# A change to a kernel

A Trainium2 kernel in raw Bass. Each change is traced through the code before it is run; then its result is given, and at the end why.

## The inputs

From the reference program:

~~~python
D_MODEL = 1024
BATCH = 1
SEQ = 1024
DEPTH = 1
DEC_BATCH = 8
DEC_SEQ = 4
PAST_LEN = 8192
PAGE_SIZE = 128
GLA_WIDTH = D_MODEL // 2
S5_WIDTH = D_MODEL - GLA_WIDTH
GLA_HEADS = 4
GLA_DV = GLA_WIDTH // GLA_HEADS
GLA_DK = GLA_DV // 2
GLA_RANK = 16
GLA_TAU = 16.0
GLA_CHUNK = 64
S5_GROUP_CH = 16
S5_GROUPS = S5_WIDTH // S5_GROUP_CH
S5_STATE = 64
PEER_KEYS = 128
PEER_EXPERTS = PEER_KEYS * PEER_KEYS
PEER_HEADS = 8
PEER_DQ = 256
PEER_TOPK = 16
PEER_BLOCK = 128
EPS = 1e-6
SPLIT_SIZES = (GLA_HEADS * GLA_DK, GLA_HEADS * GLA_DK, GLA_WIDTH, GLA_WIDTH, GLA_RANK, S5_WIDTH)
IN_COLS = sum(SPLIT_SIZES)
SPLIT_POINTS = tuple(int(v) for v in np.cumsum(SPLIT_SIZES)[:-1])
kernel_name = 'hymba_gla_s5_peer_step'
_drawn_inputs = setup_inputs
def setup_inputs(seed: int = 0) -> dict:
    key = jax.random.key(seed)
    ks = iter(jax.random.split(key, 40))
    f32 = jnp.float32
    def nrm(shape, scale):
        return scale * jax.random.normal(next(ks), shape, f32)
    Ld = DEPTH
    n_idx = jnp.arange(S5_STATE, dtype=f32)
    return {
        'x_prompt': nrm((BATCH, SEQ, D_MODEL), 1.0),
        'x_sample': nrm((DEC_BATCH, DEC_SEQ, D_MODEL), 1.0),
        'state_gla': nrm((Ld, DEC_BATCH, GLA_HEADS, GLA_DK, GLA_DV), 4.0),
        'state_s5_re': nrm((Ld, DEC_BATCH, S5_GROUPS, S5_STATE), 1.0),
        'state_s5_im': nrm((Ld, DEC_BATCH, S5_GROUPS, S5_STATE), 1.0),
        'norm1': 1.0 + nrm((Ld, D_MODEL), 0.02),
        'w_in': nrm((Ld, D_MODEL, IN_COLS), D_MODEL ** -0.5),
        'w_a2': nrm((Ld, GLA_RANK, GLA_HEADS * GLA_DK), GLA_RANK ** -0.5),
        'b_a2': 2.0 + nrm((Ld, GLA_HEADS * GLA_DK), 0.1),
        'gla_norm': 1.0 + nrm((Ld, GLA_HEADS, GLA_DV), 0.02),
        's5_lam_re': -0.5 + nrm((Ld, S5_GROUPS, S5_STATE), 0.01),
        's5_lam_im': math.pi * n_idx + nrm((Ld, S5_GROUPS, S5_STATE), 0.01),
        's5_log_dt': jax.random.uniform(next(ks), (Ld, S5_GROUPS), f32, math.log(1e-3), math.log(1e-1)),
        's5_b_re': nrm((Ld, S5_GROUPS, S5_STATE, S5_GROUP_CH), (2 * S5_GROUP_CH) ** -0.5),
        's5_b_im': nrm((Ld, S5_GROUPS, S5_STATE, S5_GROUP_CH), (2 * S5_GROUP_CH) ** -0.5),
        's5_c_re': nrm((Ld, S5_GROUPS, S5_GROUP_CH, S5_STATE), (2 * S5_STATE) ** -0.5),
        's5_c_im': nrm((Ld, S5_GROUPS, S5_GROUP_CH, S5_STATE), (2 * S5_STATE) ** -0.5),
        's5_d': nrm((Ld, S5_WIDTH), 1.0),
        'w_glu': nrm((Ld, S5_WIDTH, S5_WIDTH), S5_WIDTH ** -0.5),
        'b_glu': nrm((Ld, S5_WIDTH), 0.02),
        'w_out': nrm((Ld, D_MODEL, D_MODEL), D_MODEL ** -0.5),
        'norm2': 1.0 + nrm((Ld, D_MODEL), 0.02),
        'peer_wq': nrm((Ld, D_MODEL, PEER_HEADS * PEER_DQ), D_MODEL ** -0.5),
        'peer_keys': nrm((Ld, PEER_HEADS, 2, PEER_KEYS, PEER_DQ // 2), (PEER_DQ // 2) ** -0.5),
        'peer_u': nrm((Ld, PEER_EXPERTS, D_MODEL), D_MODEL ** -0.5),
        'peer_v': nrm((Ld, PEER_EXPERTS, D_MODEL), PEER_HEADS ** -0.5),
        'final_norm': 1.0 + nrm((D_MODEL,), 0.02),
    }
def setup_inputs(seed=0):
    import zlib
    import numpy as np
    out = dict(_drawn_inputs(seed))
    spreads = {}
    factors = {'gla_norm': 9.349,
     's5_lam_re': 47.456,
     'b_glu': 73.714,
     'final_norm': 21.918,
     'norm2': 11.021}
    for name, (base, spread) in spreads.items():
        noise = np.random.default_rng([zlib.crc32(name.encode()), seed]).standard_normal(out[name].shape)
        drawn = base * np.exp(spread * noise) if base else spread * noise
        out[name] = __import__('jax').numpy.asarray(drawn.astype(out[name].dtype))
    for name, factor in factors.items():
        out[name] = (out[name] * factor).astype(out[name].dtype)
    return out
~~~

## The kernel

This version passes the check below. Parts that the changes do not touch are left out, as marked.

~~~python
import math
from contextlib import ExitStack
import concourse.bass as bass
from concourse import mybir
ALU = mybir.AluOpType
ACT = mybir.ActivationFunctionType
AX = mybir.AxisListType
F32 = mybir.dt.float32
F32R = mybir.dt.float32r
I32 = mybir.dt.int32
U32 = mybir.dt.uint32
U16 = mybir.dt.uint16
P = 128
D = 1024
# ... lines 15 to 29 left out
NM = SEQ // SC
# ... lines 31 to 34 left out
NK = 128
PH = 8
TOPK = 16
NE = NK * NK
NSEL = PH * TOPK
QC, KC, VC, GTC, AC, UC = 0, 256, 512, 1024, 1536, 1552
def rows(t):
    return P if t < NTP else TS
def to_boundary(ctx, nc, name, taken, side="left", boundary=ALIGN):
    if taken % boundary:
        ctx.enter_context(nc.sbuf_tensor("gap_" + name, [P, (boundary - taken % boundary) // 4], F32, side=side))
# ... lines 46 to 55 left out
        self.sem, self.n = sem, 0
    def up(self, k=1):
# ... lines 58 to 61 left out
class Zones:
    def __init__(self, ctx, nc, sizes):
        self.room = {}
        for name, n in sizes:
            self.room[name] = ctx.enter_context(nc.sbuf_tensor("zone_" + name, [P, n], F32))
# ... lines 67 to 74 left out
class Shapes:
    def __init__(self, ctx, nc):
        def sb(name, shape):
            return ctx.enter_context(nc.sbuf_tensor("sh_" + name, shape, F32))
# ... lines 79 to 111 left out
class Params:
    def __init__(self, ctx, nc):
        def sb(name, shape):
            return ctx.enter_context(nc.sbuf_tensor("s5_" + name, shape, F32))
# ... lines 116 to 121 left out
    def load_rows(self, queue, A, rows, loaded):
        lam, ldt, dd = rows
        for i, n in enumerate(("s5_lam_re", "s5_lam_im")):
            queue.dma_start(lam[:, i], A[n][0].rearrange("(q h) p -> q (h p)", h=2)).then_inc(loaded, 16)
        queue.dma_start(ldt[:], A["s5_log_dt"][0].rearrange("(q h) -> q h", h=2)).then_inc(loaded, 16)
        queue.dma_start(dd[:], A["s5_d"][0].rearrange("(g c) -> g c", c=GCH)).then_inc(loaded, 16)
    def load(self, queue, A):
        for i, n in enumerate(("s5_b_re", "s5_b_im")):
            queue.dma_start(self.bin[:, i], A[n][0].rearrange("(q h) p c -> (h p) q c", h=2)).then_inc(self.loaded, 16)
        for i, n in enumerate(("s5_c_re", "s5_c_im")):
            queue.dma_start(self.cin[:, i], A[n][0].rearrange("(a g) c p -> (g c) a p", a=CA)).then_inc(self.c_loaded, 16)
def norm1(nc, A, tiles, gain, h_t, params, weights):
    with ExitStack() as ctx:
        def sb(name, shape, dt=F32):
            return ctx.enter_context(nc.sbuf_tensor("n1_" + name, shape, dt))
        def sem(name):
            return new_sem(nc, "n1_" + name)
# ... lines 139 to 163 left out
        def _(sp):
            for t in range(NT):
                sp.dma_start(x_sb[t][0:rows(t), :], tiles[t]).then_inc(x_loaded[t], 16)
# ... lines 167 to 169 left out
            for buf, src, loaded in weights:
                sp.dma_start(buf, src).then_inc(loaded, 16)
# ... lines 172 to 227 left out
        def _(dve):
            dve.wait_ge(gain_turned, 1)
            nc.vector.tensor_copy(gain_sb[:], tg[:]).then_inc(gain_ready, 1)
            def mean(t):
                r = rows(t)
                dve.wait_ge(sums, t + 1)
                nc.vector.tensor_scalar(ss[0:r, t:t + 1], ss[0:r, t:t + 1], 1.0 / D, EPS,
                                        ALU.mult, ALU.add).then_inc(minv, 1)
# ... lines 236 to 270 left out
        self.first, self.reader = {}, []
# ... lines 272 to 280 left out
def front(nc, A, O, h_t, params, w, w_loaded, zones, us_nat, shapes, fac, fac_s):
    with ExitStack() as ctx:
        def sb(name, shape, dt=F32):
            return ctx.enter_context(nc.sbuf_tensor("fr_" + name, shape, dt))
        def sem(name):
            return new_sem(nc, "fr_" + name)
# ... lines 287 to 359 left out
        def _(sp):
            sp.dma_start(wa[:], w_dram[:, :, AC:AC + RANK]).then_inc(small_loaded, 16)
            sp.dma_start(wa2[:], A["w_a2"][0]).then_inc(small_loaded, 16)
            sp.dma_start(ba2[:], A["b_a2"][0].rearrange("(c p) -> p c", p=P)).then_inc(small_loaded, 16)
            sp.dma_start(bg[:], A["b_glu"][0].rearrange("(k p) -> p k", p=P)).then_inc(small_loaded, 16)
            for i, n in enumerate(("state_s5_re", "state_s5_im")):
                sp.dma_start(s0_in[:, i, :], A[n][0].rearrange("s (q h) p -> (s q) (h p)", h=2)).then_inc(state_loaded, 16)
# ... lines 367 to 648 left out
        def _(dve):
# ... lines 650 to 682 left out
            nc.vector.tensor_scalar(nrot, ang, 0.15915494309189535, ROUND, ALU.mult, ALU.add).then_inc(step, 1)
# ... lines 684 to 688 left out
            for part in TWO_PI:
                nc.vector.scalar_tensor_tensor(out=ang, in0=nrot, scalar=-part, in1=ang,
                                               op0=ALU.mult, op1=ALU.add).then_inc(step, 1)
# ... lines 692 to 703 left out
            nc.vector.tensor_scalar(q[:, 2, :], a1[:, 0, :], -1.0, None, ALU.add).then_inc(step, 1)
# ... lines 705 to 765 left out
            nc.vector.tensor_tensor(kk[:, :, 0, :], kk[:, :, 0, :], dg, ALU.add).then_inc(kk_ready, 1)
# ... lines 767 to 786 left out
            room = [x.rearrange("p (q m) -> p q m", m=NM) for x in flat]
# ... lines 788 to 798 left out
            nc.vector.tensor_copy(room[0], r8[:].unsqueeze(2).broadcast_to([P, GP, NM])).then_inc(step, 1)
            s.up()
            settle()
            nc.vector.memset(room[0][:, :, 0], 0.0).then_inc(step, 1)
# ... lines 803 to 805 left out
            for i in range(2):
                g = rot[i].rearrange("p q m -> p (q m)")
                nc.vector.tensor_tensor_scan(g, flat[0], g, 0.0, ALU.mult, ALU.add).then_inc(step, 1)
# ... lines 809 to 854 left out
            NCH = SEQ // GC
# ... lines 856 to 863 left out
            for c in range(2):
                nc.vector.tensor_tensor_scan(t1[:, c, :], shapes.keep[:], la_t[:, c, :], 0.0, ALU.mult, ALU.add).then_inc(step, 1)
# ... lines 866 to 883 left out
def gla_out(nc, qk_t, qz, v_sb, g_sb, fac, fac_s, shapes, gla_norm, state_in, state_prompt, state_sample,
            o_b, w_out, x_tiles, x2_tiles, ss2, lead):
    with ExitStack() as ctx:
        def sb(name, shape, dt=F32):
            return ctx.enter_context(nc.sbuf_tensor("gl_" + name, shape, dt))
        def ps(name, shape):
            return ctx.enter_context(nc.psum_tensor("gl_" + name, shape, F32))
        def sem(name):
            return new_sem(nc, "gl_" + name)
# ... lines 893 to 934 left out
        def _(sp):
            sp.dma_start(gn[:], gla_norm).then_inc(gn_loaded, 16)
            for t in range(3):
                sp.dma_start(x[t][0:rows(t)], x_tiles[t]).then_inc(x_loaded[t], 16)
# ... lines 939 to 943 left out
            for t in range(3, NT):
                sp.wait_ge(stored[t % 3], 16 * (t // 3))
                sp.wait_ge(summed, t - 2)
                sp.dma_start(x[t % 3][0:rows(t)], x_tiles[t]).then_inc(x_loaded[t % 3], 16)
# ... lines 948 to 957 left out
        def _(pool):
            for t in range(NT):
                for half in range(2):
                    pool.wait_ge(added[half], t + 1)
                pool.dma_start(x2_tiles[t], x[t % 3][0:rows(t)]).then_inc(stored[t % 3], 16)
# ... lines 963 to 1067 left out
        def _(act):
# ... lines 1069 to 1078 left out
            for t in range(NT):
                r = rows(t)
# ... lines 1081 to 1090 left out
        def _(dve):
# ... lines 1092 to 1101 left out
            def state(t, c):
# ... lines 1103 to 1115 left out
                for p in range(2):
                    ins = nc.vector.scalar_tensor_tensor(out=S[:, p, :], in0=S[:, p, :], scalar=fac[:, 2, p, n:n + 1],
                                                         in1=kvf[:, p, :], op0=ALU.mult, op1=ALU.add)
                ins.then_inc(s_ready, 1)
                dve.wait_ge(s_ready, n + 1)
            def norm(t):
                r = rows(t)
                dve.wait_ge(squared, t + 1)
                nc.vector.tensor_reduce(ssum[0:r], sq[0:r], AX.X, ALU.add).then_inc(local, 1)
                dve.wait_ge(local, ls.up())
                nc.vector.tensor_scalar(ssum[0:r], ssum[0:r], 1.0 / DV, EPS, ALU.mult, ALU.add).then_inc(step, 1)
# ... lines 1127 to 1136 left out
            def store_out(t):
                r = rows(t)
# ... lines 1139 to 1143 left out
            def residual(t, half):
                if t < 0:
                    return
                xs = x[t % 3][0:rows(t), half * W4:(half + 1) * W4]
                dve.wait_ge(mixed[half], t + 1)
                dve.wait_ge(x_loaded[t % 3], 16 * (t // 3 + 1))
                nc.vector.tensor_tensor(xs, mo[half][0:rows(t)], xs, ALU.add).then_inc(added[half], 1)
# ... lines 1151 to 1159 left out
            def new_states(g):
# ... lines 1161 to 1163 left out
                for b in range(2):
                    some = Ss[:, g, 4 * b:4 * b + 4]
                    nc.vector.tensor_tensor(some, some, kvs[b], ALU.add).then_inc(local, 1)
# ... lines 1167 to 1170 left out
            for t in range(NT):
                r = rows(t)
# ... lines 1173 to 1205 left out
NU = 2 * PH
# ... lines 1207 to 1211 left out
FIRSTS = tuple(ORDER[s] * P + (HALF_P if s == NT - 1 else 0) for s in range(NT))
ND = 6
TD = sum(HEIGHTS[:ND])
NSP = 2
TSP = NSP * P + LAST
WB = TD // 2
NB3 = (WB, WB, TSP)
PACKS = ((0, P - HALF_P), (P - HALF_P, TS))
NXS = NSP + len(PACKS)
# ... lines 1221 to 1226 stand in the diff
    return col // NSEL if col < PACK_AT[0] else NSP + int(col >= PACK_AT[1])
def packs():
    for i, (first, n) in enumerate(PACKS):
        for g in range(P // n):
            yield i, slice(g * n, (g + 1) * n), slice(first, first + n)
# ... lines 1232 to 1239 left out
class Lead:
    def __init__(self, ctx, nc, gain, wq):
        self.ctx, self.gain, self.wq = ctx, gain, wq
# ... lines 1243 to 1246 left out
    def place(self, nc):
        to_boundary(self.ctx, nc, "right", 32, "right", 256)
        self.room = self.ctx.enter_context(nc.sbuf_tensor("lead", [P, 3, D], F32, side="right"))
        self.x, self.wide = self.room[:, 0], self.room[:, 1]
        self.raw = self.room[:, 2].rearrange("p (k n) -> p k n", n=P)
    def in_memory(self, engine, t):
        engine.wait_ge(self.stored[t % 3], 16 * (t // 3 + 1))
    def load(self, sp, x2_tiles):
        self.in_memory(sp, ORDER[VISITS[0]])
        sp.dma_start(self.x, x2_tiles[ORDER[VISITS[0]]]).then_inc(self.x_in, 16)
        sp.dma_start(self.wide, self.gain.rearrange("(o d) -> o d", o=1).broadcast_to([P, D])).then_inc(self.wide_in, 16)
        sp.dma_start(self.raw, wq_block(self.wq, 0)).then_inc(self.w_in, 16)
def peer_scores(nc, lead, up, tiles, ss2, wq, keys, h_d, xs, s_sb, keys_room, idx, gate, raw):
    with ExitStack() as ctx:
        def sb(name, shape, dt=F32):
            return ctx.enter_context(nc.sbuf_tensor("pq_" + name, shape, dt))
        def sem(name):
            return new_sem(nc, "pq_" + name)
        HALF = KD // 2
        NX, NHN = 4, 3
        spare = s_sb.rearrange("p t u k -> p t (u k)").rearrange("p t (i d) -> p (t i) d", d=D)
# ... lines 1268 to 1270 left out
        wide = lead.wide
        raws = [lead.raw] + [spare[:, NX + NHN + b].rearrange("p (k n) -> p k n", n=P) for b in range(1, 4)]
        raws += [lead.x.rearrange("p (k n) -> p k n", n=P)]
# ... lines 1274 to 1277 left out
        with ExitStack() as early:
            h_s = early.enter_context(nc.sbuf_tensor("h_s", [P, 2, KD, TSP], F32R, side="right"))
        q_t1 = ctx.enter_context(nc.sbuf_tensor("pq_q_t1", [P, TD], F32, side="right"))
        room = ctx.enter_context(nc.sbuf_tensor("pq_choice", [P, Choice.SIZE], F32, side="right"))
        q_few, q_t = [q_t0[:, TD:T], raw], [q_t0[:, 0:TD], q_t1[:]]
# ... lines 1283 to 1290 left out
        w_loaded, keys_loaded = [lead.w_in] + [sem(f"w_loaded{b}") for b in range(1, 5)], sem("keys_loaded")
# ... lines 1292 to 1298 left out
        choice = Choice(nc, "pq", room, s_sb, None, idx, gate, FIRST_CHOICE)
        block = ctx.enter_context(nc.Block())
        def home(s):
            return (h_d, s * P) if s < ND else ([h_s[:, x] for x in range(2)], (s - ND) * P)
        def normed_rows(i):
            s = VISITS[i]
            if s < ND:
                return hn_sb[i % NHN]
            return xs[:, s - ND, :] if s < NT - 1 else x_pack
# ... lines 1308 to 1317 left out
        def _(sp):
            def load_x(i):
# ... lines 1320 to 1322 left out
                lead.in_memory(sp, ORDER[s])
                if s == NT - 1:
                    lead.in_memory(sp, NTP)
# ... lines 1326 to 1347 left out
            for i, own, source_own in packs():
                if i == 0:
                    sp.wait_ge(normed, VISITS.index(NT - 1) + 1)
                sp.dma_start(xs[own, NSP + i, :], x_pack[source_own]).then_inc(packed, 16)
# ... lines 1352 to 1365 left out
        def _(pe):
# ... lines 1367 to 1386 left out
            def project(b, n):
                at = number(b, n)
                pe.wait_ge(w_lo, b + 1)
                pe.wait_ge(low, 2 * (VISITS.index(NT - 1) + 1) if b < NU else 2 * NT)
                if at >= 3:
                    pe.wait_ge(q_stored, at - 2)
# ... lines 1393 to 1398 left out
            def scores(c, bank, slots):
                for s in slots:
                    q, first = (q_t[c % 2], s * P) if s < ND else (q_few[c % 2], (s - ND) * P)
# ... lines 1402 to 1405 left out
            def score_few(c):
# ... lines 1407 to 1410 left out
                scores(c, pk[:].rearrange("p j n -> p (j n)"), range(ND, NT)).then_inc(few_done, 1)
# ... lines 1412 to 1437 left out
        def _(act):
# ... lines 1439 to 1452 left out
            def keep(b, n):
                c, at = b % NU, number(b, n)
                act.wait_ge(q_done, at + 1)
# ... lines 1456 to 1460 left out
                nc.scalar.activation(out, pq[at % 3][:, 0:WB], ACT.Copy).then_inc(q_stored, 1)
# ... lines 1462 to 1485 left out
        def _(dve):
# ... lines 1487 to 1489 left out
            def norm(i):
                s = VISITS[i]
                r = height(s)
                if i == 0:
                    dve.wait_ge(lead.x_in, 16)
# ... lines 1495 to 1517 left out
            def store_few(c):
# ... lines 1519 to 1521 left out
                nc.vector.tensor_copy(s_sb[:, ND:NT - 1, c, :], pk[:, 0:NSP, :])
                nc.vector.tensor_copy(s_sb[0:LAST, NT - 1, c, :], pk[0:LAST, NSP, :]).then_inc(few_stored, 1)
            def store(c):
                if c == 0:
# ... lines 1526 to 1528 left out
                    nc.vector.memset(s_sb[HALF_P:P, ND - 1], 0.0).then_inc(cleared, 1)
# ... lines 1530 to 1538 left out
            nc.vector.tensor_scalar(mean[:], ss2, 1.0 / D, EPS, ALU.mult, ALU.add).then_inc(meaned, 1)
# ... lines 1540 to 1542 left out
            dve.wait_ge(lead.wide_in, 16)
            for i in range(NT):
# ... lines 1545 to 1547 left out
                if i >= 1:
# ... lines 1549 to 1551 left out
                    if i - 1 in KEYS_AT:
                        if KEYS_AT[i - 1] == 0:
                            for t in range(NT - 3, NT):
                                lead.in_memory(dve, t)
# ... lines 1556 to 1577 left out
class Up:
    NB = 3
    NU_IN = 3
    def __init__(self, ctx, nc, lead, u_d, act_d):
        def sem(name):
            return nc.alloc_semaphore("up_" + name)
        self.nc, self.u_d, self.act_d = nc, u_d, act_d
        self.u_sb = [lead.room[:, b] for b in range(self.NU_IN)]
        self.ident = ctx.enter_context(nc.sbuf_tensor("up_ident", [P, P], F32))
# ... lines 1587 to 1591 left out
    def place(self, ctx, nc, h):
        def sb(name, shape, dt=F32):
            return ctx.enter_context(nc.sbuf_tensor("up_" + name, shape, dt, side="right"))
# ... lines 1595 to 1602 left out
    def load(self, sp, n):
# ... lines 1604 to 1606 left out
        sp.dma_start(self.u_sb[b], self.u_d[n * NK:(n + 1) * NK, :]).then_inc(self.u_in[b], 16)
# ... lines 1608 to 1641 left out
    def gelu(self, act, n, c):
# ... lines 1643 to 1645 left out
        self.nc.scalar.activation(self.a_sb[c][:], self.pa[c][:, 0:WB], ACT.Gelu_apprx_tanh).then_inc(self.a_act, 1)
# ... lines 1647 to 1651 left out
class Rows:
    def __init__(self, ctx, nc, tag, table, idx, first, count, given, more):
        self.nc, self.table, self.idx, self.first, self.count = nc, table, idx, first, count
        self.buf = given + [ctx.enter_context(nc.sbuf_tensor(f"{tag}_row{b}", [P, D], F32))[:] for b in range(more)]
        self.n = len(self.buf)
# ... lines 1657 to 1676 stand in the diff
        out = acc[:, slot_of(col), :]
        self.nc.vector.scalar_tensor_tensor(out=out, in0=self.buf[i % self.n], scalar=w[:, col:col + 1], in1=out,
                                            op0=ALU.mult, op1=ALU.add).then_inc(self.used, 1)
PART = 28
EX_POINT = 20
FIRST_CHOICE = (6, 7)
CHOICE = (8, 0, 1, 2, 3, 4, 5)
# ... lines 1684 to 1686 left out
ROWS_A_TILE = 21
ROWS_TOPK = ROWS_A_TILE * len(CHOICE)
# ... lines 1689 to 1696 left out
class Choice:
    SIZE = 4872
    def __init__(self, nc, tag, room, s_sb, sel_t, idx, gate, order):
        self.nc, self.s_sb, self.sel_t, self.idx, self.gate, self.order = nc, s_sb, sel_t, idx, gate, order
        self.sparse = sum(t >= ND for t in order)
        taken = 0
        def part(n):
            nonlocal taken
            taken += n
            return room[:, taken - n:taken]
        self.w2 = part(NU * NK).rearrange("p (u k) -> p u k", k=NK)
        self.places = part(NSEL * TOPK // 2).bitcast(U16).rearrange("p (m s) -> p m s", m=TOPK)
        self.top = part(PH * 2 * TOPK).rearrange("p (h i k) -> p h i k", i=2, k=TOPK)
        self.ids = part(PH * 2 * TOPK).bitcast(U32).rearrange("p (h i k) -> p h i k", i=2, k=TOPK)
        self.ids_h = part(NSEL).bitcast(U16).rearrange("p (i m h) -> p i m h", i=2, h=PH)
        self.pos_h = part(NSEL).bitcast(U16).rearrange("p (i k h) -> p i k h", i=2, h=PH)
        self.fin = part(NSEL).rearrange("p (h k) -> p h k", k=TOPK)
        self.pos = part(NSEL).bitcast(U32).rearrange("p (h k) -> p h k", k=TOPK)
        self.res = part(3 * NSEL).rearrange("p (i h k) -> p i h k", i=3, k=TOPK)
        self.ex = part(NSEL).rearrange("p (h k) -> p h k", k=TOPK)
        self.idx_s = part(NSEL).bitcast(U32)
        self.gate_s = part(NSEL)
        self.sums = part(PH)
        assert taken == self.SIZE
        def sem(name):
            return new_sem(nc, tag + "_" + name)
# ... lines 1723 to 1739 left out
    def select(self, act, q, pt):
        t = self.order[q]
        act.wait_ge(self.turned, q - self.sparse + 1)
        self.nc.scalar.activation(self.sel_t[:, :, t * P:t * P + height(t)], pt[:, 0:3, 0:height(t)], ACT.Copy
                                  ).then_inc(self.stored, 1)
    def tile(self, dve, q, beside):
# ... lines 1746 to 1754 left out
        sparse = t >= ND
# ... lines 1756 to 1788 left out
        for a0, a1, width, c0 in BLOCKS:
            n = a1 - a0
            did(v.tensor_tensor(cand[:, :, c0:c0 + n * width].rearrange("p h (a b) -> p h a b", b=width),
                                top[:, :, 0, a0:a1].unsqueeze(3).broadcast_to([P, PH, n, width]),
                                top[:, :, 1, 0:width].unsqueeze(2).broadcast_to([P, PH, n, width]), ALU.add))
# ... lines 1794 to 1876 left out
def peer_topk(nc, s_sb, sel_t, u_d, up, xs, idx, gate, raw):
    with ExitStack() as ctx:
        room = ctx.enter_context(nc.sbuf_tensor("tk_choice", [P, Choice.SIZE], F32))
        choice = Choice(nc, "tk", room, s_sb, sel_t, idx, gate, CHOICE)
        rest = s_sb[:, FIRST_CHOICE[0]:FIRST_CHOICE[0] + 2].rearrange("p t u k -> p (t u k)").rearrange("p (b d) -> p b d", d=D)
        rows_u = Rows(ctx, nc, "tr", u_d, idx, 0, ROWS_TOPK, [rest[:, b] for b in range(4)], 0)
# ... lines 1883 to 1889 left out
        def _(pool):
            choice.make_places()
            pool.wait_ge(choice.shaped, 1)
            for i in range(ROWS_TOPK):
                rows_u.fetch(pool, i)
        @block.sync
        def _(sp):
            up.load(sp, 2)
            up.load(sp, 3)
            for n in range(UP_TOPK):
# ... lines 1900 to 1902 left out
                if n == A_TILE + 3:
                    sp.wait_ge(choice.chosen, 1)
                    for i, own, source_own in packs():
                        cols = slice(PACK_AT[i], PACK_AT[i] + PACKS[i][1])
                        sp.dma_start(idx[own, cols], choice.idx_s[source_own, own]).then_inc(packed, 16)
                        sp.dma_start(gate[own, cols], choice.gate_s[source_own, own]).then_inc(packed, 16)
# ... lines 1909 to 1941 left out
        def _(dve):
# ... lines 1943 to 1945 left out
            def beside(q, point):
                for m in range(lows_by(q, point - 1), lows_by(q, point)):
                    up.low(dve, 2 + m // 2, m % 2)
                first = ROWS_A_TILE * q
                for i in range(first + ROWS_A_TILE * point // PART, first + ROWS_A_TILE * (point + 1) // PART):
                    rows_u.dot(dve, i, xs, raw)
# ... lines 1952 to 1955 left out
GE = 4
WCH = 64
NCH = TD // WCH
# ... lines 1959 to 1965 left out
class Lower:
    def __init__(self, ctx, nc, up, v_d, w_d, act_d):
        self.ctx, self.nc, self.v_d, self.w_d, self.act_d = ctx, nc, v_d, w_d, act_d
        self.room = ctx.enter_context(nc.sbuf_tensor("room", [P, NK * WCH], F32, side="right"))
        own = [self.room[:, 0:2 * D], self.room[:, 2 * D:2 * D + 4 * TD], self.room[:, 2 * D + 4 * TD:2 * D + 8 * TD]]
        self.v = [own[0][:, b * D:(b + 1) * D] for b in range(2)]
# ... lines 1972 to 1979 left out
    def place_first(self, nc):
        self.wx = [[self.ctx.enter_context(nc.sbuf_tensor("lo_wx0", [P, 2 * TD], F32R, side="right"))[:]]]
    def place(self, ctx, nc):
        def sb(name, shape):
            return ctx.enter_context(nc.sbuf_tensor("lo_" + name, shape, F32R))[:]
        vx = self.from_up + [[sb(f"vx{n}{x}", [P, D]) for x in "hl"] for n in range(3, 2 * GE)]
        wx = self.wx[0] + [sb(f"wx{n}", [P, 2 * TD]) for n in range(1, 2 * GE)]
        self.vx, self.wx = [vx[0:GE], vx[GE:]], [wx[0:GE], wx[GE:]]
    def tokens(self, wx, s, y):
        if s == ND - 1:
# ... lines 1990 to 2015 left out
    def load_v(self, sp, m):
        sp.dma_start(self.v[m % 2], self.v_d[m * NK:(m + 1) * NK, :]).then_inc(self.v_in[m % 2], 16)
    def load_wa(self, sp, r):
        m = 2 * r
        sp.dma_start(self.w[r % 2], self.w_d[:, :, m:m + 2, :]).then_inc(self.w_in[r % 2], 16)
        sp.dma_start(self.a[r % 2], self.act_d[m:m + 2].rearrange("m j t -> j m t")).then_inc(self.a_in[r % 2], 16)
def groups_at(s):
# ... lines 2023 to 2042 stand in the diff
        wrote_first, wrote_last = sem("wrote_first"), sem("wrote_last")
        block = ctx.enter_context(nc.Block())
        @block.gpsimd
        def _(pool):
# ... lines 2047 to 2053 stand in the diff
                own = slice(piece * NK // PIECES, (piece + 1) * NK // PIECES)
                done = wrote[buffer_of(c)] if c < NCH - 1 else wrote_first if piece == 0 else wrote_last
                sp.dma_start(w_d[:, c, own].rearrange("j i t -> j (i t)"),
                             wb[buffer_of(c)][:, own].rearrange("j i t -> j (i t)")).then_inc(done, 16)
            def all_wrote():
# ... lines 2059 to 2064 stand in the diff
                    up.keep(sp, n, 0)
                    if n + 4 < NK:
                        up.load(sp, n + 4)
                if k == 2 and n < NK - 1:
                    up.keep(sp, n, 1)
# ... lines 2070 to 2080 left out
                if s == STEPS - 6:
                    all_wrote()
                    lower.load_wa(sp, 0)
                    lower.load_v(sp, 0)
                    lower.load_v(sp, 1)
                if s == STEPS - 3:
                    lower.load_wa(sp, 1)
# ... lines 2088 to 2093 stand in the diff
                    dve.wait_ge(made, g - NHB + 1)
                hb = g % NHB
                nc.vector.tensor_tensor(hot_j[:, hb], iota[:].unsqueeze(1).broadcast_to([P, BT, P]),
                                        sel_t[:, 1, g * BT:(g + 1) * BT].unsqueeze(2).broadcast_to([P, BT, P]),
                                        ALU.is_equal)
                for j in range(BT):
                    tok = slice(g * BT + j, g * BT + j + 1)
                    ins = nc.vector.tensor_scalar(hot_i[:, hb, j, :], iota[:], sel_t[:, 0, tok], sel_t[:, 2, tok],
                                                  ALU.is_equal, ALU.mult)
                ins.then_inc(hot, 1)
            for s in range(STEPS + 2):
                if s < STEPS:
                    for g in groups_at(s):
                        one_hots(g)
                n, k = UP_TOPK + (s - 2) // 3, (s - 2) % 3
                if s >= 2 and k == 1 and n + 2 < NK:
                    up.low(dve, n + 2, 0)
# ... lines 2111 to 2117 stand in the diff
        @block.tensor
        def _(pe):
            for s in range(STEPS):
                n, k = UP_TOPK + s // 3, s % 3
                if k == 0:
# ... lines 2123 to 2128 left out
                for g in groups_at(s):
                    pe.wait_ge(hot, g + 1)
                    if g >= 2:
                        pe.wait_ge(stored, g - 1)
                    for j in range(BT):
                        mm = nc.tensor.matmul(pw[g % 2][:, j, :], hot_j[:, g % NHB, j, :], hot_i[:, g % NHB, j, :],
                                              start=True, stop=True)
# ... lines 2136 to 2141 stand in the diff
                    up.gelu(act, n, 0)
                if k == 1 and n + 2 < NK:
                    up.high(act, n + 2, 0)
                    up.high(act, n + 2, 1)
# ... lines 2146 to 2155 left out
            lower.high_v(act, 0)
            act.wait_ge(made, BANKS)
            lower.high_w(act, 0)
NG = NK // GE
OUTS = 2 * ND
OUT_SLOTS = (ND - 1,) + tuple(range(ND - 1))
FIRST_ROW = 12
ROWS_EARLY = 18
FINAL = tuple(range(ND, NT)) + (ND - 1,) + tuple(range(ND - 1))
# ... lines 2165 to 2171 stand in the diff
            return ctx.enter_context(nc.sbuf_tensor("pd_" + name, shape, dt))
        def sem(name):
# ... lines 2174 to 2180 stand in the diff
        gain, sq, x_s = rows_v.buf[0], rows_v.buf[1], rows_v.buf[2][0:LAST]
        fold = [raw[:, i * LAST:(i + 1) * LAST] for i in range(len(PACKS))]
        ss, rinv, rstd = (raw[:, len(PACKS) * LAST + i * NT:len(PACKS) * LAST + (i + 1) * NT] for i in range(3))
        acc_in = [sem(f"acc_in{s}") for s in range(ND)]
        accs_in, accs_zero, half_zero = sem("accs_in"), sem("accs_zero"), sem("half_zero")
# ... lines 2186 to 2189 left out
        active, weighed = sem("active"), sem("weighed")
        block = ctx.enter_context(nc.Block())
        def tile(s):
            if s < ND:
                return acc[0:height(s), s, :]
            return acc_s[:, s - ND, :] if s < NT - 1 else x_s
        @block.sync
        def _(sp):
            def load(m):
                if m % 2 == 0 and m >= 4:
                    sp.wait_ge(w_lo, m - 2)
                    lower.load_wa(sp, m // 2)
                sp.wait_ge(v_lo, m - 1)
                lower.load_v(sp, m)
            def load_acc(s):
                sp.dma_start(tile(s), x2_tiles[s]).then_inc(acc_in[s], 16)
            load(2)
            load_acc(ND - 1)
# ... lines 2208 to 2212 left out
            load_acc(2)
            load(5)
            load_acc(3)
            load_acc(4)
# ... lines 2217 to 2230 stand in the diff
                if s == NT - 1:
                    for (first, n), y in zip(PACKS, y_tiles[s]):
                        sp.dma_start(y, x_s[first:first + n]).then_inc(written, 16)
                else:
# ... lines 2235 to 2237 left out
        def _(pool):
            nc.gpsimd.memset(acc[HALF_P:P, ND - 1, :], 0.0).then_inc(half_zero, 1)
            pool.wait_ge(half_zero, 1)
            nc.gpsimd.memset(acc_s[:, NSP:NXS, :], 0.0).then_inc(accs_zero, 1)
            pool.wait_ge(weighed, 1)
# ... lines 2243 to 2245 left out
            for n, (i, own, source_own) in enumerate(packs()):
                if n >= 1:
                    pool.wait_ge(shaped, n)
                some = fold[i][:, source_own]
# ... lines 2250 to 2260 stand in the diff
                    act.wait_ge(o_done, OUTS * (g - 1))
                lower.high_v(act, m)
                lower.high_w(act, m)
                if m == 1:
                    up.gelu(act, NK - 1, 1)
            def square(i):
                s = FINAL[i]
                if s == ND - 1:
                    act.wait_ge(taken, 4)
# ... lines 2270 to 2276 stand in the diff
                    act.wait_ge(summed, i)
                r = height(s)
                nc.scalar.activation(sq[0:r], tile(s), ACT.Square, accum_out=ss[0:r, i:i + 1]).then_inc(summed, 1)
            def root(i):
# ... lines 2281 to 2287 left out
        def _(dve):
            def add(g, o):
                s, half = OUT_SLOTS[o // 2], o % 2
                out = acc[:, s, half * W4:(half + 1) * W4]
                dve.wait_ge(o_done, OUTS * g + o + 1)
                if g == 0 and half == 0:
                    dve.wait_ge(acc_in[s], 16)
                    if s == ND - 1:
                        dve.wait_ge(half_zero, 1)
                if g >= 1:
                    dve.wait_ge(o_added, OUTS * (g - 1) + o + 1)
                nc.vector.tensor_tensor(out, po[(OUTS * g + o) % NPO][:], out, ALU.add).then_inc(o_added, 1)
            def inverse(i):
                r = height(FINAL[i])
                dve.wait_ge(summed, i + 1)
                nc.vector.tensor_scalar(ss[0:r, i:i + 1], ss[0:r, i:i + 1], 1.0 / D, EPS, ALU.mult, ALU.add).then_inc(meaned, 1)
# ... lines 2304 to 2316 left out
            def take_half():
                for half in range(2):
                    dve.wait_ge(folded, 3 + half)
                    nc.vector.tensor_copy(acc[0:HALF_P, ND - 1, half * W4:(half + 1) * W4], pf[half][0:HALF_P, :]).then_inc(taken, 1)
            for m in range(1, GE):
                lower.multiply(dve, m)
# ... lines 2323 to 2329 stand in the diff
                    m = GE * (g + 1) + o // 3
                    if g == 0:
                        add(g, o)
                    if m < NK:
                        (lower.multiply, lower.low_v, lower.low_w)[o % 3](dve, m)
                    if g >= 1:
                        add(g, o)
# ... lines 2337 to 2343 stand in the diff
                            take_samples()
                        if o == FOLD_AT:
                            take_half()
                        for i in INVERSE_AFTER.get(o, ()):
# ... lines 2348 to 2354 left out
        def _(pe):
            def product(g, o, e):
                s, half = OUT_SLOTS[o // 2], o % 2
                parts = ((0, None), (1, None)) if s == ND - 1 else PARTS
                for x, y in parts:
                    mm = nc.tensor.matmul(po[(OUTS * g + o) % NPO][:], lower.tokens(wx[g % 2][e], s, y),
# ... lines 2361 to 2368 left out
                    if e == GE - 1:
                        mm.then_inc(o_done, 1)
            for g in range(NG):
                pe.wait_ge(v_lo, GE * (g + 1))
# ... lines 2373 to 2379 stand in the diff
                                                  start=(i == 0), stop=(i == len(PACKS) - 1))
                        mm.then_inc(folded, 1)
                for o in range(NPO if g == 0 else 0, OUTS):
                    at = OUTS * g + o
                    if g == NG - 1 and o == FOLD_AT:
                        pe.wait_ge(taken, 2)
                        pe.wait_ge(o_added, OUTS * g + 2)
                        for half in range(2):
                            nc.tensor.matmul(pf[half][0:HALF_P, :], fold[0][:, 0:HALF_P], acc[:, ND - 1, half * W4:(half + 1) * W4],
                                             start=True, stop=True).then_inc(folded, 1)
                    if at >= NPO:
                        pe.wait_ge(o_added, at - NPO + 1)
# ... lines 2392 to 2394 left out
def mixers(nc, A, O, x_tiles, x2_tiles, ss2, lead):
    with ExitStack() as ctx:
        zones = Zones(ctx, nc, OUTER + KEPT)
        shapes = Shapes(ctx, nc)
        fac = ctx.enter_context(nc.sbuf_tensor("fac", [P, 3, 2, SEQ // GC], F32))
        fac_s = ctx.enter_context(nc.sbuf_tensor("fac_s", [P, 2, NSEQ], F32))
        with ExitStack() as c3:
            h_t = c3.enter_context(nc.sbuf_tensor("h_t", [P, KD, T], F32))
            w = [c3.enter_context(nc.sbuf_tensor(f"pj_w{b}", [P, KD, WP], F32)) for b in range(2)]
            w_loaded = [new_sem(nc, f"pj_w_loaded{b}") for b in range(2)]
            params = Params(c3, nc)
            w_dram = A["w_in"][0].rearrange("(k p) c -> p k c", p=P)
            norm1(nc, A, x_tiles, A["norm1"][0], h_t, params,
                  [(w[b][:], w_dram[:, :, PIECES_IN[b]:PIECES_IN[b] + WP], w_loaded[b]) for b in range(2)])
            us_nat = c3.enter_context(nc.sbuf_tensor("us_nat", [TS, W4], F32))
            zones.room.update(Zones(c3, nc, INNER).room)
            front(nc, A, O, h_t, params, w, w_loaded, zones, us_nat, shapes, fac, fac_s)
        lead.place(nc)
        gla_out(nc, zones.view("qk", "c t", c=4, t=T), zones.view("s_all", "h t", h=H, t=T),
                zones.view("v", "s c", s=NT, c=W4), zones.view("g", "s c", s=NT, c=W4), fac, fac_s, shapes,
                A["gla_norm"][0], A["state_gla"][0], O[2][0, 0], O[5][0], zones.view("o_b", "c t", c=4, t=T),
                A["w_out"][0], x_tiles, x2_tiles, ss2, lead)
def build(nc, A, O):
# ... lines 2418 to 2420 left out
    x2_d = nc.dram_tensor("x2_d", [NT * P, D], F32).ap()
    w_d = nc.dram_tensor("w_d", [NK, NCH, NK, WCH], F32).ap()
    act_d = nc.dram_tensor("act_d", [NK, NK, TD], F32).ap()
    x2_tiles = [x2_d[t * P:t * P + rows(t), :] for t in range(NT)]
    u_d, v_d = A["peer_u"][0], A["peer_v"][0]
    with nc.allow_non_contiguous_dma(reason="biases and S5 parameters, a few kilobytes"):
        x2_order = [x2_d[FIRSTS[s]:FIRSTS[s] + height(s), :] for s in range(NT)]
        y_order = [(O[0][0, FIRSTS[s]:FIRSTS[s] + height(s), :],) for s in range(NT - 1)]
        y_order += [(O[0][0, FIRSTS[-1]:SEQ, :], O[1].rearrange("s j d -> (s j) d"))]
        with ExitStack() as ctx:
            ss2 = ctx.enter_context(nc.sbuf_tensor("ss2", [P, NT], F32))
            lead = Lead(ctx, nc, A["norm2"][0], A["peer_wq"][0])
            mixers(nc, A, O, tiles(A["x_prompt"], A["x_sample"]), x2_tiles, ss2[:], lead)
            clear_sems(nc)
            LIVE_SEMS.extend(lead.sems())
            chosen = ctx.enter_context(nc.sbuf_tensor("chosen", [P, 3, COLS], F32))
            idx, gate, raw = chosen[:, 0].bitcast(U32), chosen[:, 1], chosen[:, 2]
            to_boundary(ctx, nc, "left", 64, boundary=256)
            up = Up(ctx, nc, lead, u_d, act_d)
            turns = ExitStack()
            with ExitStack() as c1:
                xs = c1.enter_context(nc.sbuf_tensor("xs", [P, NXS, D], F32))
                h_d = [c1.enter_context(nc.sbuf_tensor(f"h_d{x}", [P, KD, TD], F32R)) for x in "hl"]
                sel_t = c1.enter_context(nc.sbuf_tensor("sel_t", [P, 3, TD], F32))
                with ExitStack() as c2:
                    s_sb = c2.enter_context(nc.sbuf_tensor("s_sb", [P, NT, NU, NK], F32))
                    peer_scores(nc, lead, up, x2_order, ss2[:], A["peer_wq"][0], A["peer_keys"][0], h_d, xs,
                                s_sb[:], sel_t[:], idx, gate, raw)
                    up.place(ctx, nc, h_d)
                    up.place_turns(turns, nc)
# ... lines 2451 to 2460 stand in the diff
        'w_out', 'norm2', 'peer_wq', 'peer_keys', 'peer_u', 'peer_v', 'final_norm']
_OUTS = [(1, SEQ, D), (NSEQ, SLEN, D), (1, 1, H, DK, DV), (1, 1, G, ST), (1, 1, G, ST),
         (1, NSEQ, H, DK, DV), (1, NSEQ, G, ST), (1, NSEQ, G, ST)]
def kernel(**inputs):
    import numpy as _np
# ... lines 2466 to 2477 left out
~~~

## The check

Each version is built for the chip and then run in the instruction-level simulator with its race detector on. The run must end, and the outputs must be finite and agree with the reference within bounds. A version can fail by a data race, a semaphore race, a deadlock, NaN or inf, wrong values, a read of memory that it has not written, or a refusal by the build. The simulator fills memory that was never written with NaN and refuses most reads of bytes that still belong to an earlier tile.

## Change 1, to the kernel above

~~~diff
--- before.py
+++ after.py
@@ -1221,6 +1221,7 @@
 PACKED = sum(P // n for _, n in PACKS)
 PACK_AT = (NSP * NSEL, NSP * NSEL + PACKS[0][1])
 COLS = NSP * NSEL + LAST
+V_EARLY = 36
 def height(s):
     return HEIGHTS[s]
 def slot_of(col):
@@ -1657,20 +1658,23 @@
         self.fetched = [new_sem(nc, f"{tag}_fetched{b}") for b in range(self.n)]
         self.used = new_sem(nc, f"{tag}_used")
     def fetch(self, pool, i):
+        self.fetch_of(pool, i, self.table, self.first + i)
+    def dot(self, dve, i, xs, raw):
+        self.dot_of(dve, i, self.first + i, xs, raw)
+    def add(self, dve, i, w, acc):
+        self.add_of(dve, i, self.first + i, w, acc)
+    def fetch_of(self, pool, i, table, col):
         if i >= self.n:
             pool.wait_ge(self.used, i - self.n + 1)
-        col = self.first + i
-        pool.indirect_dma_start(self.buf[i % self.n], None, self.table,
+        pool.indirect_dma_start(self.buf[i % self.n], None, table,
                                 bass.IndirectOffsetOnAxis(ap=self.idx[:, col:col + 1], axis=0)
                                 ).then_inc(self.fetched[i % self.n], 16)
-    def dot(self, dve, i, xs, raw):
-        col = self.first + i
+    def dot_of(self, dve, i, col, xs, raw):
         row = self.buf[i % self.n]
         dve.wait_ge(self.fetched[i % self.n], 16 * (i // self.n + 1))
         self.nc.vector.tensor_tensor_reduce(row, row, xs[:, slot_of(col), :], 1.0, 0.0, ALU.mult, ALU.add,
                                             raw[:, col:col + 1]).then_inc(self.used, 1)
-    def add(self, dve, i, w, acc):
-        col = self.first + i
+    def add_of(self, dve, i, col, w, acc):
         dve.wait_ge(self.fetched[i % self.n], 16 * (i // self.n + 1))
         if i >= 1:
             dve.wait_ge(self.used, i)
@@ -2023,20 +2027,23 @@
     return range(min(BANKS, BANKS * s // (STEPS - EARLY)), min(BANKS, BANKS * (s + 1) // (STEPS - EARLY)))
 def buffer_of(c):
     return (c + NCH) % 2
-def peer_gates(nc, sel_t, w_d, u_d, up, lead, xs, idx, raw, lower):
+def peer_gates(nc, sel_t, w_d, u_d, v_d, up, lead, xs, x2_first, idx, gate, raw, lower):
     with ExitStack() as ctx:
         def sb(name, shape, dt=F32):
             return ctx.enter_context(nc.sbuf_tensor("pg_" + name, shape, dt))
         def sem(name):
             return new_sem(nc, "pg_" + name)
         BC = WCH // BT
-        NR = COLS - ROWS_TOPK
+        NR = COLS - ROWS_TOPK + V_EARLY
+        def v_before(i):
+            return V_EARLY * i // NR
         iota = sb("iota", [P, P])
         with ExitStack() as hots:
             hot_i, hot_j = (hots.enter_context(nc.sbuf_tensor("pg_hot_" + x, [P, NHB, BT, P], F32, side="right")) for x in "ij")
         lower.place_first(nc)
         wb = [lower.room[:].rearrange("p (i t) -> p i t", t=WCH), sb("wb1", [P, NK, WCH])]
-        rows_u = Rows(ctx, nc, "gr", u_d, idx, ROWS_TOPK, NR, [], 4)
+        rows = Rows(ctx, nc, "gr", u_d, idx, 0, NR, [], 4)
+        active, weighed, acc_in = sem("active"), sem("weighed"), sem("acc_in")
         pw = [ctx.enter_context(nc.psum_tensor(f"pg_pw{b}", [P, BT, P], F32)) for b in range(2)]
         shaped, hot, made, stored = sem("shaped"), sem("hot"), sem("made"), sem("stored")
         wrote = [sem(f"wrote{b}") for b in range(2)]
@@ -2047,7 +2054,11 @@
             nc.gpsimd.iota(iota[:], [[1, P]], base=0, channel_multiplier=0,
                            allow_small_or_imprecise_dtypes=True).then_inc(shaped, 1)
             for i in range(NR):
-                rows_u.fetch(pool, i)
+                n = v_before(i)
+                if v_before(i + 1) > n:
+                    rows.fetch_of(pool, i, v_d, n)
+                else:
+                    rows.fetch_of(pool, i, u_d, ROWS_TOPK + i - n)
         @block.sync
         def _(sp):
             def write(c, piece):
@@ -2059,6 +2070,7 @@
                 for b in range(2):
                     sp.wait_ge(wrote[b], 16 * PIECES * sum(buffer_of(c) == b for c in range(NCH - 1)))
                 sp.wait_ge(wrote_first, 16)
+            sp.dma_start(xs[:, 0, :], x2_first).then_inc(acc_in, 16)
             for s in range(STEPS):
                 n, k = UP_TOPK + s // 3, s % 3
                 if k == 1:
@@ -2088,6 +2100,8 @@
             sp.wait_ge(wrote_last, 16 * (PIECES - 1))
         @block.vector
         def _(dve):
+            dve.wait_ge(active, 1)
+            nc.vector.tensor_tensor(gate[:, 0:NSEL], gate[:, 0:NSEL], raw[:, 0:NSEL], ALU.mult).then_inc(weighed, 1)
             dve.wait_ge(shaped, 1)
             def one_hots(g):
                 if g >= NHB:
@@ -2111,7 +2125,14 @@
                     up.low(dve, n + 2, 1)
                 if s < STEPS:
                     for i in range(NR * s // (STEPS - 2), min(NR, NR * (s + 1) // (STEPS - 2))):
-                        rows_u.dot(dve, i, xs, raw)
+                        n = v_before(i)
+                        if v_before(i + 1) > n:
+                            if n == 0:
+                                dve.wait_ge(weighed, 1)
+                                dve.wait_ge(acc_in, 16)
+                            rows.add_of(dve, i, n, gate, xs)
+                        else:
+                            rows.dot_of(dve, i, ROWS_TOPK + i - n, xs, raw)
             lower.multiply(dve, 0)
             lower.low_v(dve, 0)
             lower.low_w(dve, 0)
@@ -2136,6 +2157,7 @@
                     mm.then_inc(made, 1)
         @block.scalar
         def _(act):
+            nc.scalar.activation(raw[:, 0:NSEL], raw[:, 0:NSEL], ACT.Gelu_apprx_tanh).then_inc(active, 1)
             for s in range(STEPS):
                 n, k = UP_TOPK + s // 3, s % 3
                 if k == 0:
@@ -2165,7 +2187,7 @@
 FOLD_AT = 3
 INVERSE_AFTER = {0: (0,), 1: (1,), 2: (2,), 5: (3,), 6: (4,), 7: (5,), 9: (6,), 11: (7,)}
 def rows_by(at):
-    return max(0, min(COLS, COLS * at // (OUTS * NG - ROWS_EARLY - FIRST_ROW)))
+    return max(0, min((COLS - V_EARLY), (COLS - V_EARLY) * at // (OUTS * NG - ROWS_EARLY - FIRST_ROW)))
 def peer_down(nc, v_d, up, lead, lower, x2_tiles, acc, acc_s, idx, gate, raw, final_norm, y_tiles):
     with ExitStack() as ctx:
         def sb(name, shape, dt=F32):
@@ -2174,7 +2196,7 @@
             return new_sem(nc, "pd_" + name)
         lower.place(ctx, nc)
         vx, wx, mul, v_lo, w_lo = lower.vx, lower.wx, lower.mul, lower.v_lo, lower.w_lo
-        rows_v = Rows(ctx, nc, "dr", v_d, idx, 0, COLS, [lead.room[:, b] for b in range(3)], 2)
+        rows_v = Rows(ctx, nc, "dr", v_d, idx, V_EARLY, COLS - V_EARLY, [lead.room[:, b] for b in range(3)], 2)
         NPO = 6
         po = [ctx.enter_context(nc.psum_tensor(f"pd_po{b}", [P, W4], F32)) for b in range(NPO)]
         pf = up.pa
@@ -2217,14 +2239,14 @@
             up.all_kept(sp)
             load(6)
             load(7)
-            for s in range(NSP):
+            for s in range(1, NSP):
                 sp.dma_start(acc_s[:, s, :], x2_tiles[ND + s]).then_inc(accs_in, 16)
             sp.wait_ge(accs_zero, 1)
             for i, (first, n) in enumerate(PACKS):
                 sp.dma_start(acc_s[0:n, NSP + i, :], x2_tiles[NT - 1][first:first + n]).then_inc(accs_in, 16)
             for m in range(2 * GE, NK):
                 load(m)
-            sp.wait_ge(rows_v.used, COLS)
+            sp.wait_ge(rows_v.used, COLS - V_EARLY)
             sp.dma_start(gain, final_norm.rearrange("(o d) -> o d", o=1).broadcast_to([P, D])).then_inc(gain_loaded, 16)
             for i, s in enumerate(FINAL):
                 sp.wait_ge(ready, i + 1)
@@ -2250,11 +2272,11 @@
                 nc.gpsimd.affine_select(out=some, in_=some, compare_op=ALU.not_equal, fill=1.0, base=-own.start,
                                         pattern=[[-1, PACKS[i][1]]], channel_multiplier=1).then_inc(shaped, 1)
             pool.wait_ge(mul, 2 * GE - 1)
-            for i in range(COLS):
+            for i in range(COLS - V_EARLY):
                 rows_v.fetch(pool, i)
         @block.scalar
         def _(act):
-            nc.scalar.activation(raw[:], raw[:], ACT.Gelu_apprx_tanh).then_inc(active, 1)
+            nc.scalar.activation(raw[:, NSEL:], raw[:, NSEL:], ACT.Gelu_apprx_tanh).then_inc(active, 1)
             for m in range(1, NK):
                 g, e = m // GE, m % GE
                 if e == 0 and g >= 2:
@@ -2270,7 +2292,7 @@
                 elif s < ND:
                     act.wait_ge(o_added, OUTS * (NG - 1) + 2 * s + 4)
                 elif s < NT - 1:
-                    act.wait_ge(rows_v.used, COLS)
+                    act.wait_ge(rows_v.used, COLS - V_EARLY)
                 else:
                     act.wait_ge(taken, 2)
                 if i >= 1:
@@ -2323,7 +2345,7 @@
                 lower.low_v(dve, m)
                 lower.low_w(dve, m)
             dve.wait_ge(active, 1)
-            nc.vector.tensor_tensor(gate[:], gate[:], raw[:], ALU.mult).then_inc(weighed, 1)
+            nc.vector.tensor_tensor(gate[:, NSEL:], gate[:, NSEL:], raw[:, NSEL:], ALU.mult).then_inc(weighed, 1)
             dve.wait_ge(weighed, 1)
             for g in range(NG):
                 for o in range(OUTS):
@@ -2337,7 +2359,7 @@
                     at = OUTS * g + o - FIRST_ROW
                     for i in range(rows_by(at), rows_by(at + 1)):
                         if i == 0:
-                            dve.wait_ge(accs_in, 16 * NXS)
+                            dve.wait_ge(accs_in, 16 * (NXS - 1))
                         rows_v.add(dve, i, gate, acc_s)
                     if g == NG - 1:
                         if o == 0:
@@ -2373,7 +2395,7 @@
                 pe.wait_ge(w_lo, GE * (g + 1))
                 if g == NG - 1:
                     pe.wait_ge(shaped, PACKED)
-                    pe.wait_ge(rows_v.used, COLS)
+                    pe.wait_ge(rows_v.used, COLS - V_EARLY)
                     for half in range(2):
                         for i in range(len(PACKS)):
                             mm = nc.tensor.matmul(pf[half][0:LAST, :], fold[i][:], acc_s[:, NSP + i, half * W4:(half + 1) * W4],
@@ -2451,10 +2473,10 @@
                     peer_topk(nc, s_sb[:], sel_t[:], u_d, up, xs, idx, gate, raw)
                 clear_sems(nc)
                 lower = Lower(ctx, nc, up, v_d, w_d, act_d)
-                peer_gates(nc, sel_t, w_d, u_d, up, lead, xs, idx, raw, lower)
+                peer_gates(nc, sel_t, w_d, u_d, v_d, up, lead, xs, x2_order[ND], idx, gate, raw, lower)
                 turns.close()
+            acc_s = ctx.enter_context(nc.sbuf_tensor("acc_s", [P, NXS, D], F32))
             acc = ctx.enter_context(nc.sbuf_tensor("acc", [P, ND, D], F32))
-            acc_s = ctx.enter_context(nc.sbuf_tensor("acc_s", [P, NXS, D], F32))
             peer_down(nc, v_d, up, lead, lower, x2_order, acc, acc_s, idx, gate, raw, A["final_norm"], y_order)
 _INS = ['x_prompt', 'x_sample', 'state_gla', 'state_s5_re', 'state_s5_im', 'norm1', 'w_in', 'w_a2', 'b_a2', 'gla_norm',
         's5_lam_re', 's5_lam_im', 's5_log_dt', 's5_b_re', 's5_b_im', 's5_c_re', 's5_c_im', 's5_d', 'w_glu', 'b_glu',
~~~

### Trace

1. The diff, hunk by hunk.
- `V_EARLY = 36`: new constant.
- `Rows`: `fetch`, `dot` and `add` become wrappers over `fetch_of`, `dot_of` and `add_of`, which take the table or column explicitly.
- `peer_gates`: `NR` grows by 36. One `rows` ring of 4 buffers serves U and V. New semaphores are `active`, `weighed` and `acc_in`.
- Its pool loop interleaves V rows. SP loads `x2_first` into `xs[:, 0, :]`. DVE multiplies `gate[:, 0:NSEL]` by `raw`. The row loop mixes adds and dots. ACT applies Gelu to `raw[:, 0:NSEL]`.
- `peer_down`: 316 rows instead of 352, starting at column 36. The slot 0 load goes, so `accs_in` is expected from 3 DMAs. Gelu and the gate product cover `NSEL:` only.
- `build`: `acc_s` is now allocated before `acc`.

2. The constants. `PACKS` is ((0,64),(64,32)) with `P`=128, `HALF_P`=64 and `TS`=32, so `LAST`=96, `COLS`=256+96=352, `NXS`=4. `ROWS_TOPK`=21*7=147, so `NR`=352-147+36=241. Trips: i=0 gives `v_before(0)`=0 and `v_before(1)`=0, a U row at column 147. At i=6, 36*7//241=1 exceeds 0, so V row 0. At i=120, 36*120//241=17 and 36*121//241=18, so V row 17. At i=240, 35 becomes 36, so V row 35. U columns run 147 to 351, 205 of them, and 205+36=241. The pool and DVE loops use the same formula, so tables and columns agree.

3. Does the shared ring hold together? Pool waits `used` for i-4+1 before refilling buffer i%4. A dot and an add each increment `used` once, and each waits `fetched[i % 4]` for 16*(i//4+1). At i=6, buffer 2 expects 32 and the fetch needed `used` at 3. At i=240, buffer 0 expects 976, its 61st fetch. An add also waits `used` for i, so every earlier row operation has finished, the previous add into the same accumulator among them. A dot that follows an add uses another row buffer. Ring and counts close.

4. Does the new load of `xs[:, 0, :]` destroy a value still needed? Remaining dots start at column 147, and `slot_of(147)` is 147//128=1. Slot 0 was used only by columns 0 to 127, already dotted in the `peer_topk` block. `x2_order[ND]` is a full 128-row tile: `TSP = NSP * P + LAST` leaves only the last slot short. The x2 stores were awaited through `lead.in_memory` in `peer_scores`. The first V add waits `acc_in` for 16. Data landing is covered, since the Trainium skill's DMA page says the full 16 means all data landed.

5. Are `raw` and `gate` ready and ordered? Columns 0 to 127 of `raw` were made by topk rows 0 to 146. `gate` columns 0 to 255 belong to slots 6 and 7, the `FIRST_CHOICE`. ACT raises `active` on its Gelu; DVE waits for it, multiplies, raises `weighed`, and the n==0 add waits for that. This meets the Vector page's warning that a same-engine read after write needs a semaphore. Later dots write `raw` columns from 147, disjoint from ACT's 0 to 127. In `peer_down` the other half, `NSEL:`, is treated once. No column is weighed twice.

6. Can this deadlock? The ACT Gelu has no predecessor wait, and SP issues the `xs` load before its loop. DVE's first wait therefore ends. Pool depends only on `used`, and DVE's row waits are on pool's fetches, on DVE's own `used` and `weighed`, and on `acc_in`. All 241 rows fall in steps up to `STEPS - 2` by the range formula. No cycle shows.

7. `peer_down` counts. `Rows` starts at 36 with count 316; fetches and adds run 316 times. `rows_by` at 384-12=372 is past 384-18-12=354, so the cap 316 is reached. Printed waits on `rows_v.used` all read `COLS - V_EARLY`. `accs_in` gets one DMA for slot 1 and two packs, 48, matching `16 * (NXS - 1)`. Lines 2304 to 2316 are left out and cannot be checked for another count. The printed counts close.

8. Who writes `acc_s[:, 0, :]`, under that name, before its first read? Before the change SP loaded it with `range(NSP)`. Now the loop is `range(1, NSP)`, and the gpsimd memset covers `NSP:NXS`, slots 2 and 3. Nothing printed writes slot 0 of `acc_s`. The first add has i=0, column 36, slot 0: `scalar_tensor_tensor(out=out, ..., in1=out)` reads `acc_s[:, 0, :]` as its accumulator.

9. Are the bytes at least the right ones physically? `xs` is the first left-side tensor of `c1`, of shape [P, NXS, D]. The printed allocations of `up.place`, of `Lower`'s constructor and of `place_first` are on the right side. After `c1` closes, the next left-side tensor is `acc_s`, now first and of the same shape. It therefore sits on `xs`, and slot 0 holds x2 plus 36 V rows. This is why `acc` and `acc_s` were swapped. The values would be correct as raw memory.

10. Is such an inheritance accepted? `xs` was a different tensor, closed with `c1`, and `acc_s` is a fresh one over its bytes. The check refuses most reads of bytes that still belong to an earlier tile. The last writer of slot 0 wrote it as `xs`, and no write through `acc_s` comes between. Elsewhere data is carried across phases through one living tensor: `lead.room`, `chosen`, `up.pa`, the `zones`. The printed code has no other value carried from a closed tensor to a new one. On the stated rule the read at column 36 is refused on every schedule.

11. Do other aliases change with the swap? `acc` moves above `acc_s`, over bytes of the closed `h_d`, and is loaded by `load_acc` or cleared for the lower half of slot `ND - 1` before adds. The same total is taken from the left side, so space is unchanged. In `peer_gates` only instructions and semaphores are added. This closes.

12. Weighing. Row scheduling, gates, counts and ordering agree throughout. The one certain hazard is the first `rows_v.add`, which reads slot 0 of `acc_s`, a tensor that has not written it, over what `xs` left. If ownership of bytes is tracked by tensor, the run stops there. If only physical bytes are tracked, the values are right and the version passes. The stated rule favours the refusal.

Verdict before the run: it reads memory that it has not written, or goes out of bounds (chance of passing: 39 in 100).

### Result

The version read memory that it had not written, or went out of bounds.

~~~text
RuntimeError: Attempt to read data for sbuf tensor acc_s (id: 138) accessed memory that's potentially conflicting with
  - xs (line 2464, 
~~~

## Trying a fix

Step 10 found this: the message's `acc_s` (id 138) is the fresh tensor, and its cut line 2464 belongs to the conflicting `xs`. The repair tried here keeps slot 0 in one living tensor: `xs` moves from `c1` to `ctx` and is itself handed to `peer_down`.

~~~diff
--- before.py
+++ after.py
@@ -2462,5 +2462,5 @@
             turns = ExitStack()
             with ExitStack() as c1:
-                xs = c1.enter_context(nc.sbuf_tensor("xs", [P, NXS, D], F32))
+                xs = ctx.enter_context(nc.sbuf_tensor("xs", [P, NXS, D], F32))
                 h_d = [c1.enter_context(nc.sbuf_tensor(f"h_d{x}", [P, KD, TD], F32R)) for x in "hl"]
                 sel_t = c1.enter_context(nc.sbuf_tensor("sel_t", [P, 3, TD], F32))
@@ -2476,7 +2476,6 @@
                 peer_gates(nc, sel_t, w_d, u_d, v_d, up, lead, xs, x2_order[ND], idx, gate, raw, lower)
                 turns.close()
-            acc_s = ctx.enter_context(nc.sbuf_tensor("acc_s", [P, NXS, D], F32))
             acc = ctx.enter_context(nc.sbuf_tensor("acc", [P, ND, D], F32))
-            peer_down(nc, v_d, up, lead, lower, x2_order, acc, acc_s, idx, gate, raw, A["final_norm"], y_order)
+            peer_down(nc, v_d, up, lead, lower, x2_order, acc, xs, idx, gate, raw, A["final_norm"], y_order)
 _INS = ['x_prompt', 'x_sample', 'state_gla', 'state_s5_re', 'state_s5_im', 'norm1', 'w_in', 'w_a2', 'b_a2', 'gla_norm',
         's5_lam_re', 's5_lam_im', 's5_log_dt', 's5_b_re', 's5_b_im', 's5_c_re', 's5_c_im', 's5_d', 'w_glu', 'b_glu',
~~~

Slot 0 is now written and read through `xs`. It lies below `h_d` and `sel_t` on the left, so `c1` still closes above it and the left total is unchanged. Slots 1 to 3 are reloaded or cleared as before. The remaining risks are the handover between the two blocks, where the last V add has no printed wait of its own, and a fault in left-out lines. The block boundary already carries `raw`, so a pass is likely. Chance of passing: 88 in 100.

The patched version passed the check.

The pass confirms that one live tensor closes the lifetime fault; the patched version was not run on a chip. The early adds and the later ones now share an owner that the allocator keeps. It adds no wait and gives up no part of the change. The instructions, and likely the addresses, stay the same, so what it mends is ownership, not order. If the addresses are indeed the same, the program does on a chip what it did before the patch, and the patch only quiets the check. No other printed value crosses from a closed tensor.

## Why change 1 failed

The deciding rule comes from the check's statement: most reads of bytes that still belong to an earlier tile are refused. For those reads, a new tensor over a closed one's bytes has to be written under its own name first. Before the change the load over `range(NSP)` did that for slot 0, and the first add waited for it with `dve.wait_ge(accs_in, 16 * NXS)`.

On a chip the bytes probably would have been right: both tensors have shape `[P, NXS, D]`, and the swapped allocation order appears meant to put `acc_s` where `xs` stood. That is not run, and the printed lines do not give the address.

The trace in hindsight. The verdict before the run was right. Steps 8 and 10 decided it, and both hold. The result settles step 12's doubt, "If ownership of bytes is tracked by tensor", and the named conflict shows that the two tensors overlap, as step 9 supposed. The exact base of `acc_s` in step 9 remains an inference. Step 7 rested partly on left-out lines; the patched version's pass bears out its counts. The 39 in 100 left for a pass was generous once step 10 had quoted the refusal rule.

To carry over. When a change carries a partial result from one phase to the next, check that the later phase reads it through the same live tensor, or that the value is written into the new tensor under that tensor's own name before its first read. A new tensor allocated over the closed tensor's bytes does not inherit them.
